# A change to a kernel

A Trainium2 kernel in raw Bass. Each change is traced through the code before it is run; then its result is given, and at the end why.

## The inputs

From the reference program:

~~~python
D_MODEL = 1024
BATCH = 1
SEQ = 1024
DEPTH = 1
POOL_WINDOWS = (2, 4, 8, 16)
POOL_GROUPS = len(POOL_WINDOWS)
POOL_WIDTH = D_MODEL
POOL_GROUP_DIM = POOL_WIDTH // POOL_GROUPS
SSM_EXPAND = 2
SSM_INNER = SSM_EXPAND * D_MODEL
SSM_HEAD_DIM = 64
SSM_HEADS = SSM_INNER // SSM_HEAD_DIM
SSM_GROUPS = 8
SSM_HEADS_PER_GROUP = SSM_HEADS // SSM_GROUPS
SSM_STATE = 128
SSM_CONV = 4
SSM_CHUNK = 128
SSM_CONV_DIM = SSM_INNER + 2 * SSM_GROUPS * SSM_STATE
SSM_NORM_GROUP = SSM_INNER // SSM_GROUPS
N_BRANCHES = 2
SPLITS = (
    POOL_WIDTH,
    POOL_WIDTH + SSM_INNER,
    POOL_WIDTH + SSM_INNER + SSM_CONV_DIM,
    POOL_WIDTH + SSM_INNER + SSM_CONV_DIM + SSM_HEADS,
    POOL_WIDTH + SSM_INNER + SSM_CONV_DIM + SSM_HEADS + D_MODEL,
)
IN_COLS = POOL_WIDTH + SSM_INNER + SSM_CONV_DIM + SSM_HEADS + N_BRANCHES * D_MODEL
PEER_HEADS = 8
PEER_KEYS = 128
PEER_EXPERTS = PEER_KEYS * PEER_KEYS
PEER_QUERY = 256
PEER_HALF = PEER_QUERY // 2
PEER_TOPK = 16
def setup_inputs(seed: int = 0) -> dict:
    key = jax.random.key(seed)
    ks = jax.random.split(key, 20)
    f32 = jnp.float32
    nrm = lambda k, shape, scale: jax.random.normal(k, shape, f32) * scale
    dt0 = jnp.exp(jax.random.uniform(ks[6], (DEPTH, SSM_HEADS), f32)
                  * (math.log(0.1) - math.log(0.001)) + math.log(0.001))
    return {
        "x": nrm(ks[0], (BATCH, SEQ, D_MODEL), 1.0),
        "w_in": nrm(ks[1], (DEPTH, D_MODEL, IN_COLS), D_MODEL ** -0.5),
        "pool_w": nrm(ks[2], (DEPTH, POOL_GROUPS, POOL_GROUP_DIM, POOL_GROUP_DIM), POOL_GROUP_DIM ** -0.5),
        "pool_scale": 1.0 + nrm(ks[3], (DEPTH, POOL_WIDTH), 0.02),
        "conv_w": nrm(ks[4], (DEPTH, SSM_CONV, SSM_CONV_DIM), SSM_CONV ** -0.5),
        "conv_b": nrm(ks[5], (DEPTH, SSM_CONV_DIM), 0.02),
        "dt_bias": dt0 + jnp.log(-jnp.expm1(-dt0)),
        "a_log": jnp.log(jax.random.uniform(ks[7], (DEPTH, SSM_HEADS), f32, 1.0, 16.0)),
        "d_skip": 1.0 + nrm(ks[8], (DEPTH, SSM_HEADS), 0.02),
        "ssm_norm_w": 1.0 + nrm(ks[9], (DEPTH, SSM_INNER), 0.02),
        "ssm_out": nrm(ks[10], (DEPTH, SSM_INNER, D_MODEL), SSM_INNER ** -0.5),
        "w_out": nrm(ks[11], (DEPTH, D_MODEL, D_MODEL), D_MODEL ** -0.5 * DN_BETA),
        "ln1_g": 1.0 + nrm(ks[12], (DEPTH, D_MODEL), 0.02),
        "ln1_b": nrm(ks[13], (DEPTH, D_MODEL), 0.02),
        "w_q": nrm(ks[14], (DEPTH, D_MODEL, PEER_HEADS * PEER_QUERY), D_MODEL ** -0.5),
        "sub_keys": nrm(ks[15], (DEPTH, 2, PEER_KEYS, PEER_HALF), PEER_HALF ** -0.5),
        "expert_u": nrm(ks[16], (DEPTH, PEER_EXPERTS, D_MODEL), D_MODEL ** -0.5),
        "expert_v": nrm(ks[17], (DEPTH, PEER_EXPERTS, D_MODEL), DN_BETA),
        "ln2_g": 1.0 + nrm(ks[18], (DEPTH, D_MODEL), 0.02),
        "ln2_b": nrm(ks[19], (DEPTH, D_MODEL), 0.02),
    }
def setup_inputs(seed=0):
    import zlib
    import numpy as np
    out = dict(_drawn_inputs(seed))
    spreads = {}
    factors = {'pool_scale': 3.237, 'd_skip': 3.517, 'ssm_norm_w': 2.791, 'ln2_g': 2.907, 'ln2_b': 2.842}
    for name, (base, spread) in spreads.items():
        noise = np.random.default_rng([zlib.crc32(name.encode()), seed]).standard_normal(out[name].shape)
        drawn = base * np.exp(spread * noise) if base else spread * noise
        out[name] = __import__('jax').numpy.asarray(drawn.astype(out[name].dtype))
    for name, factor in factors.items():
        out[name] = (out[name] * factor).astype(out[name].dtype)
    return out
~~~

## The kernel

This version passes the check below. Parts that the changes do not touch are left out, as marked.

~~~python
from contextlib import ExitStack
import concourse.bass as bass
from concourse import mybir
ALU = mybir.AluOpType
ACT = mybir.ActivationFunctionType
AX = mybir.AxisListType
F32 = mybir.dt.float32
U32 = mybir.dt.uint32
BF16 = mybir.dt.bfloat16
ds = bass.ds
P = 128
SEQ = 1024
D = 1024
KD = D // P
T = 256
NT = T // P
CHUNK = (1, 1, 2, 2, 2)
NC = len(CHUNK)
TILES = SEQ // P
FIRST = [sum(CHUNK[:c]) for c in range(NC + 1)]
WINDOWS = (2, 4, 8, 16)
HALO = 16
INNER = 2 * D
HEADS = 32
HD = 64
GROUPS = 8
HG = HEADS // GROUPS
GW = HG * HD
TAPS = 4
PH = 8
KEYS = 128
TOPK = 16
UNITS = NT * PH
CANDIDATES = ((1, 0, 0, 8), (1, 1, 0, 4), (0, 0, 2, 6), (0, 1, 2, 2),
              (1, 0, 8, 8), (1, 1, 4, 4), (0, 0, 8, 8), (0, 1, 4, 4), (1, 2, 2, 3), (0, 2, 3, 2), (1, 3, 3, 1))
FIRST_CAND = sum(n for _, _, _, n in CANDIDATES[:4])
NCAND = sum(n for _, _, _, n in CANDIDATES)
ALPHA = 2.0 ** 0.25
EPS = 1e-5
NEG = -1e30
LOWEST = -3.4028234663852886e38
RING = 4
AJ = 4
BA, BC, BW, BD = 8 * AJ, 12, 4, 8
BLOCKS = BA + BC + BW + BD
MA, MC, MW, MD = 12, 8, 4, 8
TA, TW, TD = 12, 4, 8
ROWS = 12
DIAGS = 8
LEAD = 28
PAIRED = 800
GROUP = 4
LEAD2 = 7
WIDE = 10
AHEAD = 5
TILE = PH * TOPK
PAIRS = TILES * TILE
WIDTHS = ((128, 28, 16, 42, 24), (40, 6, 6, 12, 12), (88, 16, 10, 34, 32), (124, 26, 16, 40, 38), (128, 28, 16, 42, 42))
EARLY = 24
BEGIN = [EARLY + sum(map(sum, WIDTHS[1:c])) - (0 if c else sum(WIDTHS[0])) for c in range(NC)]
END = EARLY + sum(map(sum, WIDTHS[1:]))
PA, PC, PW, PD = 32, 7, 16, 42
ATC = AJ * PA
ATW = ATC + 4 * PC
ATD = ATW + PW
EDGES = (0, ATC, ATW, ATD, ATD + PD, ATD + 2 * PD)
def step(c, off):
    stage = max(n for n in range(5) if EDGES[n] <= max(off, 0))
    length = EDGES[stage + 1] - EDGES[stage]
    return BEGIN[c] + sum(WIDTHS[c][:stage]) + (off - EDGES[stage]) * WIDTHS[c][stage] // length
def position(p):
    c = max(c for c in range(NC) if BEGIN[c] <= p)
    at = p - BEGIN[c]
    for stage, width in enumerate(WIDTHS[c]):
        if at < width:
            return c, EDGES[stage] + at * (EDGES[stage + 1] - EDGES[stage]) // width
        at -= width
def step_of_v(q):
    if q >= PAIRED:
        return q + LEAD2
    return min(q + LEAD, PAIRED)
DECAYS = (7, 8, 10, 11)
CONV = (0, 1, 3, 4)
FILL = 3
def made_main(c, m):
    if CHUNK[c] == NT:
        return True
    if m < AJ * MA:
        return m % MA not in DECAYS[2:]
    return not AJ * MA + MC + 2 <= m < AJ * MA + MC + 4
def made_turn(c, m):
    if m < AJ * TA:
        return not (c < FILL and m % TA in CONV or CHUNK[c] < NT and m % TA in (6, 9))
    return CHUNK[c] == NT or not AJ * TA + 2 <= m < AJ * TA + 4
def ordinals(made, n):
    table, total = [], 0
    for c in range(NC):
        table.append([])
        for m in range(n):
            table[c].append(total)
            total += made(c, m)
    return table + [[total]]
MAIN_AT = ordinals(made_main, AJ * MA + MC + MW + MD)
TURN_AT = ordinals(made_turn, AJ * TA + TW + TD)
def where(q):
    tile = q // TILE
    c = max(c for c in range(NC) if FIRST[c] <= tile)
    return c, tile - FIRST[c], q // TOPK - FIRST[c] * PH
def share_of_pe(p):
    if p >= END:
        return 0.6
    c, off = position(p)
    if off < ATC:
        return SHARES[c][0] if off % PA >= 19 else 0.0
    if off < ATW:
        return 0.0
    if off < ATD:
        return SHARES[c][1]
    return SHARES[c][2] if off < ATD + 30 else SHARES[c][3]
SHARES = ((0.0, 0.0, 0.0, 0.0), (0.0, 0.4, 0.75, 1.0), (0.0, 0.4, 0.75, 1.0), (0.4, 0.4, 0.75, 1.0), (0.4, 0.4, 0.75, 1.0))
def assign_rows():
    on_pe, due = [], 0.0
    for q in range(PAIRS):
        due += share_of_pe(step_of_v(q))
        edge = not 4 <= q % TILE < TILE - 3
        on_pe.append(due >= 1 and not edge)
        if on_pe[-1]:
            due -= 1
        elif edge:
            due = min(due, 1.0)
    order, count = [], {True: 0, False: 0}
    at = 0
    for p in range(PAIRED + 1):
        steps = [(0, p)] if p < PAIRED else []
        while at < PAIRED and step_of_v(at) == p:
            steps.append((1, at))
            at += 1
        for table, q in steps:
            by_pe = table == 1 and on_pe[q]
            count[by_pe] += 1
            order.append((table, q, by_pe, count[by_pe]))
    pairs = []
    for q in range(PAIRED, PAIRS):
        count[on_pe[q]] += 1
        pairs.append((q, on_pe[q], count[on_pe[q]]))
    return on_pe, order, pairs
ON_PE, ORDER, BOTH = assign_rows()
PLACE = {(table, q): n for n, (table, q, _, _) in enumerate(ORDER)}
PE_ORDER = [q for q in range(PAIRS) if ON_PE[q]]
PE_NUMBER = {q: n for n, q in enumerate(PE_ORDER)}
def build(nc, x, xt, wblocks, wdt, poolw, pscale, convw, convb, dtb, alog, dskip, normw,
          ln1g, ln1b, ln2g, ln2b, subkt, eu, ev, euv, out):
    with ExitStack() as ctx:
        def sb(name, shape, dt=F32):
            return ctx.enter_context(nc.sbuf_tensor(name, shape, dt))
        def pb(name):
            return ctx.enter_context(nc.psum_tensor(name, [P, 512], F32))
        def sem(name):
            return ctx.enter_context(nc.semaphore(name))
        main = pb("main0"), pb("main1")
        turn = pb("turn0"), pb("turn1")
        ybank = pb("ybank")
        stbank = pb("stbank")
        vbank = pb("vbank0"), pb("vbank1")
        ring = [sb(f"ring{r}", [P, KD, 256]) for r in range(RING)]
        xT = sb("xT", [P, KD, T])
        pw = sb("pw", [P, 2, 256])
        wdt_s = sb("wdt_s", [P, KD, HEADS])
        subk = sb("subk", [P, 2, KEYS])
        lng2, lnb2 = sb("lng2", [P, D]), sb("lnb2", [P, D])
        cw = sb("cw", [P, AJ * 4 * 2, TAPS])
        cbias = sb("cbias", [P, AJ * 4 * 2])
        psc = sb("psc", [P, KD])
        nw = sb("nw", [P, INNER // P])
        dtb_s, a_s = sb("dtb_s", [P, HEADS]), sb("a_s", [P, HEADS])
        dsk = sb("dsk", [P, INNER // P])
        ddiag = sb("ddiag", [P, 4, P])
        eps = sb("eps", [P, 1])
# ... lines 179 to 195 left out
        BT, CT = sb("BT", [P, 2, T]), sb("CT", [P, 2, T])
# ... lines 197 to 213 left out
        NTH = NT * HEADS
# ... lines 215 to 241 left out
        hb = [sb(f"hb{b}", [P, NT, D]) for b in range(2)]
# ... lines 243 to 247 left out
        hdot, hgel, hact = (sb(n, [P, 2, TOPK]) for n in ("hdot", "hgel", "hact"))
# ... lines 249 to 254 left out
        BOTHS = len(both)
# ... lines 256 to 265 left out
        xt_ready = sem("xt_ready")
        pw_ready = sem("pw_ready")
        xres_ready = sem("xres_ready")
        main_free = sem("main_free")
        w_made = sem("w_made")
        turn_ready = sem("turn_ready")
        turn_free = sem("turn_free")
        conv_raw = sem("conv_raw")
        conv_first, conv_sum, conv_out = sem("conv_first"), sem("conv_sum"), sem("conv_out")
        pool_raw, pool_done = sem("pool_raw"), sem("pool_done")
        dt_proj, dt_abs, dt_exp, dt_u, dt_ln = (sem(n) for n in ("dt_proj", "dt_abs", "dt_exp", "dt_u", "dt_ln"))
        adt_ready, acum_ready, dec_in, dec_ready = (sem(n) for n in ("adt_ready", "acum_ready", "dec_in", "dec_ready"))
        adtc_ready = sem("adtc_ready")
        l_ready = sem("l_ready")
        m_done = sem("m_done")
        y_ready, y_free, st_ready, st_used = sem("y_ready"), sem("y_free"), sem("st_ready"), sem("st_used")
        ddiag_ready, gated = sem("ddiag_ready"), sem("gated")
        rms_sqrt, rms_rstd = sem("rms_sqrt"), sem("rms_rstd")
        yn_ready = sem("yn_ready")
        pair_merged = sem("pair_merged")
        ln1_var, ln1_std, h_ready = sem("ln1_var"), sem("ln1_std"), sem("h_ready")
        topk_done = sem("topk_done")
        sm_in, sm_exp = sem("sm_in"), sem("sm_exp")
        idx_ready = sem("idx_ready")
        row_ready = [sem(f"row_ready{r}") for r in range(ROWS)]
        both_ready = [sem(f"both_ready{r}") for r in range(BOTHS)]
        dot_done = sem("dot_done")
        row_free, row_free_pe = sem("row_free"), sem("row_free_pe")
        hact_ready, vdiag_ready, vsum_read = sem("hact_ready"), sem("vdiag_ready"), sem("vsum_read")
        gelu_ready = sem("gelu_ready")
        ln2_var, ln2_std, out_ready, out_done = (sem(n) for n in ("ln2_var", "ln2_std", "out_ready", "out_done"))
        BANKS = 2
        TURNED = 10
        STATE = 1
        NCONST = 10
        def spread(ap, n):
            s = list(ap.shape)
            return ap.unsqueeze(len(s)).to_broadcast(s + [n])
        def heads(table, t, j, gg):
            return table[:, ds(t * HEADS + j * 2 * HG + gg * HG, HG)]
        def weave(slots, front, per_slot=1, after=0, rest=True):
            for n, _ in enumerate(slots):
                if n >= after:
                    for _ in range(per_slot):
                        next(front, None)
            if rest:
                for _ in front:
                    pass
        def mains(c, m):
            return MAIN_AT[c + m // len(MAIN_AT[0])][m % len(MAIN_AT[0])]
        def turns(c, m):
            return TURN_AT[c + m // len(TURN_AT[0])][m % len(TURN_AT[0])]
        def scans(c, j, s):
            return 2 * AJ * FIRST[c] + 2 * CHUNK[c] * j + s
        def emptied(eng, c, m):
            eng.wait_ge(main_free, mains(c, m) + BANKS)
        def unturned(eng, c, m):
            eng.wait_ge(turn_free, turns(c, m) + BANKS)
        def conv_tile(n):
            return (xs[:, 0:2, :], xs[:, 2:4, :], BT, CT)[n]
        def place(c, x):
            return lambda off: step(c, x + off)
        def row(table, q):
            if q >= PAIRED:
                n = q - PAIRED
                return both[n % BOTHS][:, table * D:(table + 1) * D], both_ready[n % BOTHS], (n // BOTHS + 1) * 16
            n = PLACE[table, q]
            return rows[n % ROWS], row_ready[n % ROWS], (n // ROWS + 1) * 16
        def number(table, q):
            if q >= PAIRED:
                return BOTH[q - PAIRED][2]
            return ORDER[PLACE[table, q]][3]
        def groups_before(q):
            return q // TOPK if q < PAIRED else PAIRED // TOPK + (q - PAIRED) // GROUP
        def rows_of_pe(q):
            return sum(ON_PE[:q])
        block = ctx.enter_context(nc.Block())
        @block.sync
        def _(sp):
            def load_blocks(c, b):
                for r in range(RING):
                    sp.wait_ge(block_done, c * BLOCKS + b + r + 1)
                    sp.dma_start(ring[r][:, :, :], wblocks[ds(b + r, 1), :, :].rearrange("o p (k n) -> (o p) k n", k=KD)
                                 ).then_inc(w_ready[r], 16)
                    if c == 0 and b == 0 and r == 1:
                        load_constants()
            def load_constants():
                for dst_, src in ((wdt_s[:, :, :], wdt), (dtb_s[:, :], dtb.to_broadcast([P, HEADS])),
                                  (a_s[:, :], alog.to_broadcast([P, HEADS])), (cw[:, :, :], convw),
                                  (cbias[:, :], convb), (psc[:, :], pscale), (nw[:, :], normw),
                                  (dsk[:, :], dskip), (subk[:, :, :], subkt),
                                  (lng2[:, :], ln2g.to_broadcast([P, D]))):
                    sp.dma_start(dst_, src).then_inc(const_dma, 16)
            def load_xt(c):
                sp.dma_start(xT[:, :, 0:CHUNK[c] * P], xt[:, :, ds(FIRST[c] * P, CHUNK[c] * P)]).then_inc(xt_ready, 16)
            def superchunk(c):
                for j in range(AJ):
# ... lines 363 to 372 left out
                sp.wait_ge(turn_ready, turns(c, AJ * TA) + TURNED)
                sp.dma_start(xres[:, 0:CHUNK[c], :], x[ds(FIRST[c] * P, CHUNK[c] * P), :].rearrange("(t p) d -> p t d", p=P)).then_inc(xres_ready, 16)
                sp.dma_start(lng1, ln1g.to_broadcast([P, D])).then_inc(xres_ready, 16)
                sp.dma_start(lnb1, ln1b.to_broadcast([P, D])).then_inc(xres_ready, 16)
# ... lines 377 to 379 left out
            def rest(c):
                for m in range(2):
                    load_blocks(c, BA + 16 + m * 4)
# ... lines 383 to 390 left out
        def _(pool):
# ... lines 392 to 402 left out
            pool.iota(iota[:, :], pattern=[[1, NCAND]], base=0, channel_multiplier=0,
                      allow_small_or_imprecise_dtypes=True).then_inc(const_made, 1)
            for w in range(4):
                pool.iota(pfix[:, w, :], pattern=[[1, 16]], base=1, channel_multiplier=0,
                          allow_small_or_imprecise_dtypes=True).then_inc(const_made, 1)
            for n, (table, q, _, _) in enumerate(ORDER):
                (c, _, u), k = where(q), q % TOPK
# ... lines 410 to 412 left out
                if n >= ROWS:
                    _, _, by_pe, number_ = ORDER[n - ROWS]
                    pool.wait_ge(row_free_pe if by_pe else row_free, number_)
                pool.indirect_dma_start(rows[r], None, (eu, ev)[table],
                                        bass.IndirectOffsetOnAxis(ap=idx[c % 2][:, u, k:k + 1], axis=0)
                                        ).then_inc(row_ready[r], 16)
            for n, (q, _, _) in enumerate(BOTH):
                (c, _, u), k = where(q), q % TOPK
                r = n % BOTHS
                if n == 0:
                    pool.wait_ge(block_done, NC * BLOCKS + RING)
                    pool.wait_ge(idx_ready, NC * 2)
                if n == WIDE:
                    pool.wait_ge(row_free, sum(not by_pe for _, _, by_pe, _ in ORDER))
                    pool.wait_ge(row_free_pe, sum(by_pe for _, _, by_pe, _ in ORDER))
                if n >= BOTHS:
                    _, by_pe, number_ = BOTH[n - BOTHS]
                    pool.wait_ge(row_free_pe if by_pe else row_free, number_)
                pool.indirect_dma_start(both[r], None, euv,
                                        bass.IndirectOffsetOnAxis(ap=idx[c % 2][:, u, k:k + 1], axis=0)
                                        ).then_inc(both_ready[r], 16)
        @block.tensor
        def _(pe):
            def block_in(c, turns, n):
                pe.wait_ge(w_ready[n % RING], (c * (BLOCKS // RING) + turns + n // RING + 1) * 16)
                return ring[n % RING]
            def bank(c, m, n):
                pe.wait_ge(main_free, mains(c, m + n) + 1)
                return main[mains(c, m + n) % BANKS]
            def turn_bank(c, m, n):
                pe.wait_ge(turn_free, turns(c, m + n) + 1)
                return turn[turns(c, m + n) % BANKS]
            def channels(c, dst_, w, src):
                tc = CHUNK[c] * P
                for ct in range(2):
                    for k in range(KD):
                        last = pe.matmul(dst_[:, ct * tc:(ct + 1) * tc], w[:, k, ct * P:(ct + 1) * P], src[:, k, 0:tc],
                                         start=(k == 0), stop=(k == KD - 1))
                return last
            def tokens(c, dst_, w, src):
                for t in range(CHUNK[c]):
                    for k in range(KD):
                        last = pe.matmul(dst_[:, t * 256:(t + 1) * 256], src[:, k, t * P:(t + 1) * P], w[:, k, :],
                                         start=(k == 0), stop=(k == KD - 1))
                return last
            def dt_product(c):
                pe.wait_ge(xt_ready, (c + 1) * 16)
                pe.wait_ge(st_used, scans(c, 0, 0) + STATE)
                for t in range(CHUNK[c]):
                    for k in range(KD):
                        last = pe.matmul(stbank[:, 256 + t * HEADS:256 + (t + 1) * HEADS], xT[:, k, t * P:(t + 1) * P],
                                         wdt_s[:, k, :], start=(k == 0), stop=(k == KD - 1))
                last.then_inc(dt_proj, 1)
            def dt_sums(c):
                pe.wait_ge(adt_ready, c + 1)
                nth = CHUNK[c] * HEADS
                pe.matmul(stbank[:, 320:320 + nth], upper[:, :], adt[:, 0:nth], start=True, stop=True)
                pe.matmul(stbank[:, 384:384 + nth], ones[:, :], adt[:, 0:nth], start=True, stop=True).then_inc(acum_ready, 1)
            def scan_scores(c, j, s):
                t, gg = s // 2, s % 2
                lbank = bank(c, j * MA, DECAYS[s])
                pe.matmul(lbank[:, :], ident_short[:, :], mask4, start=True, stop=False,
                          skip_group_check=True)
                for h in range(HG):
                    last = pe.matmul(lbank[:, h * P:(h + 1) * P],
                                     adtc[:, t, gg * HG + h:gg * HG + h + 1].to_broadcast([P, P]), upper[:, :],
                                     start=False, stop=(h == HG - 1), skip_group_check=True)
                last.then_inc(l_ready, 1)
            def scan_outputs(c, j, s):
                t, gg = s // 2, s % 2
                n = scans(c, j, s)
                pe.wait_ge(m_done, n + 3)
                pe.wait_ge(y_free, n + 1)
                if s >= 2:
                    pe.wait_ge(st_used, n - 1 + STATE)
                if s == 0:
                    pe.wait_ge(ddiag_ready, c * AJ + j + 1)
                pe.matmul(ybank[:, GW:2 * GW], CT[:, gg, t * P:(t + 1) * P],
                          state[:, ds(j * 2 * GW + gg * GW, GW)], start=True, stop=False, skip_group_check=True)
                for ct in range(2):
                    pe.matmul(ybank[:, ct * P:(ct + 1) * P], xs[:, 2 * gg + ct, t * P:(t + 1) * P],
                              ddiag[:, 2 * gg + ct, :], start=False, stop=False, skip_group_check=True)
                for h in range(HG):
                    last = pe.matmul(ybank[:, h * HD:(h + 1) * HD], mm[:, s % 2, h, :],
                                     xd[:, s % 2, h * HD:(h + 1) * HD], start=False, stop=(h == HG - 1),
                                     skip_group_check=True)
                last.then_inc(y_ready, 1)
                pe.wait_ge(st_used, n + STATE)
                pe.matmul(stbank[:, 0:GW], btok[:, t, gg * P:(gg + 1) * P], xdd[:, s % 2, :],
                          start=True, stop=True).then_inc(st_ready, 1)
            def convolve(c, j, n):
                pe.wait_ge(conv_raw, (c - FILL) * 4 * AJ + j * 4 + n + 1)
                dst_ = turn_bank(c, j * TA, CONV[n])
                tc = CHUNK[c] * P
                for ct in range(2):
                    for k in range(TAPS):
                        last = pe.matmul(dst_[:, ct * tc:(ct + 1) * tc], cdiag[:, ct, k, :], craw[:, n % 2, ct, k:k + tc],
                                         start=(k == 0), stop=(k == TAPS - 1))
                last.then_inc(turn_ready, 1)
# ... lines 512 to 525 left out
            def until(p):
                nonlocal at
                while at < PAIRS and step_of_v(at) < p:
                    if ON_PE[at]:
                        sum_row(at)
                    at += 1
            def front_a1(c, j, blocks):
                o = place(c, j * PA)
                tc = CHUNK[c] * P
                for n in blocks:
                    until(o((0, 2, 4, 6, 9, 13, 16)[n]))
                    w = block_in(c, j * (8 // RING), n)
                    dst_ = bank(c, j * MA, n)
                    (tokens if n == 6 else channels)(c, dst_, w, xT).then_inc(block_done, 1)
                    if n >= 3 and c >= FILL:
                        convolve(c, j, n - 3)
# ... lines 542 to 550 left out
            def front_a2(c, j):
# ... lines 552 to 571 left out
                                            BT[:, ct, t * P:(t + 1) * P], ident[:, :])
                last.then_inc(turn_ready, 1)
                for t in range(nt):
                    dst_ = turn_bank(c, j * TA, 8 + t)
                    for gg in range(2):
                        last = pe.matmul(dst_[:, gg * P:(gg + 1) * P], BT[:, gg, t * P:(t + 1) * P],
                                         CT[:, gg, t * P:(t + 1) * P], start=True, stop=True)
                    last.then_inc(turn_ready, 1)
                pe.wait_ge(adtc_ready, c * AJ + j + 1)
                unturned(pe, c, j * TA + 8)
                scan_scores(c, j, 0)
                for s in range(2 * nt):
                    if s < 2 * nt - 1:
                        scan_scores(c, j, s + 1)
                    until(o((22, 25, 28, 30)[s]))
                    scan_outputs(c, j, s)
                    if s == 0:
                        w = block_in(c, j * (8 // RING), 7)
                        tokens(c, bank(c, j * MA, 9), w, xT).then_inc(block_done, 1)
            def front_a3(c, j):
                until(step(c, (j + 1) * PA + 3))
                pe.wait_ge(yn_ready, c * AJ + j + 1)
                for gg in range(2):
                    dst_ = turn_bank(c, j * TA, 10 + gg)
                    for ct in range(2):
                        for t in range(CHUNK[c]):
                            last = pe.transpose(dst_[:, (ct * CHUNK[c] + t) * P:(ct * CHUNK[c] + t + 1) * P],
                                                yg[:, t, gg * GW + ct * P:gg * GW + (ct + 1) * P], ident[:, :])
                    last.then_inc(turn_ready, 1)
            def front_pair(c, q):
                o = place(c, ATC + q * PC)
# ... lines 603 to 618 left out
            def front_w(c):
                o = place(c, ATW)
                pe.wait_ge(pair_merged, (c + 1) * 4)
                for t in range(CHUNK[c]):
# ... lines 623 to 631 left out
                    if t == CHUNK[c] - 1:
                        pe.wait_ge(w_made, 2 * FIRST[c + 1])
                        pe.sem_inc(block_done, BW)
                until(o(8))
# ... lines 636 to 638 left out
                for t in range(CHUNK[c]):
                    until(o(10 + 4 * t))
                    pe.wait_ge(h_ready, FIRST[c] + t + 1)
                    for half in range(2):
                        dst_ = turn_bank(c, AJ * TA, 2 * t + half)
# ... lines 644 to 648 left out
                def query(i, hh):
                    w = block_in(c, (BA + BC + BW) // RING + i, hh)
                    dst_ = bank(c, AJ * MA + MC + MW + i * 4, hh)
                    channels(c, dst_, w, hT).then_inc(block_done, 1)
                def score(i, hh):
                    emptied(pe, c, AJ * MA + MC + MW + i * 4 + hh + 1)
                    dst_ = turn_bank(c, AJ * TA + TW + i * 4, hh)
                    for t in range(CHUNK[c]):
                        for side in range(2):
                            n = t * 2 + side
                            last = pe.matmul(dst_[:, n * KEYS:(n + 1) * KEYS], qT[:, hh % 2, side, t * P:(t + 1) * P],
                                             subk[:, side, :], start=True, stop=True)
                    last.then_inc(turn_ready, 1)
# ... lines 662 to 726 left out
        def _(act):
            def filled(c, blocks, m):
                act.wait_ge(block_done, c * BLOCKS + blocks + RING)
                return main[mains(c, m) % BANKS]
            def turned(c, m, n):
                act.wait_ge(turn_ready, turns(c, m + n) + 1 + TURNED)
                return turn[turns(c, m + n) % BANKS]
# ... lines 734 to 748 left out
            def conv_weights(c, j, n):
                if c < FILL:
                    return
                for ct in range(2):
                    for k in range(TAPS):
                        last = act.activation(cdiag[:, ct, k, :], ident[:, :], ACT.Copy,
                                              scale=cw[:, ds(j * 8 + n * 2 + ct, 1), k:k + 1].rearrange("p a b -> p (a b)"))
                last.then_inc(conv_raw, 1)
            def raw_conv(c, j, n):
# ... lines 758 to 767 left out
                act.drain()
                last = act.copy(tail, craw[:, n % 2, :, tc:tc + 3])
                if c < FILL:
                    last.then_inc(conv_first, 1)
            def front_dt(c, part):
                nth = CHUNK[c] * HEADS
                if part == 0:
                    act.wait_ge(dt_abs, c + 1)
                    act.activation(dte[:, 0:nth], dte[:, 0:nth], ACT.Exp).then_inc(dt_exp, 1)
                elif part == 1:
                    act.wait_ge(dt_u, c + 1)
                    act.activation(dtl[:, 0:nth], dtu[:, 0:nth], ACT.Ln).then_inc(dt_ln, 1)
                else:
                    act.wait_ge(dec_in, c + 1)
                    act.activation(dst[:, 0:nth], dst[:, 0:nth], ACT.Exp)
                    act.activation(eacum[:, 0:nth], stbank[:, 320:320 + nth], ACT.Exp)
                    act.activation(cdec[:, 0:nth], stbank[:, 384:384 + nth], ACT.Exp).then_inc(dec_ready, 1)
            at = 0
            def gelu(q, n):
                b, k = q // TOPK % 2, q % TOPK
                if q >= PAIRED:
                    act.wait_ge(dot_done, q + n - PAIRED)
                else:
                    act.wait_ge(row_free, number(0, q + n - 1))
                act.activation(hgel[:, b, k:k + n], hdot[:, b, k:k + n], ACT.Gelu).then_inc(gelu_ready, 1)
            def diagonal(q):
                n, g = PE_NUMBER[q], q // TOPK
                act.wait_ge(hact_ready, groups_before(q) + 1)
                if n >= DIAGS:
                    act.wait_ge(row_free_pe, n - DIAGS + 1)
                act.activation(vdiag[:, n % DIAGS, :], ident[:, :], ACT.Copy,
                               scale=hact[:, g % 2, q % TOPK:q % TOPK + 1]).then_inc(vdiag_ready, 1)
            def tile_std(t):
                act.wait_ge(ln2_var, t + 1)
                act.activation(pstd[:, :], pstd[:, :], ACT.Sqrt).then_inc(ln2_std, 1)
            def tile_out(t):
                act.wait_ge(out_ready, t + 1)
                act.dma_start(out[ds(t * P, P), :], acc[t % 2][:, :]).then_inc(out_done, 16)
            def until(p):
                nonlocal at
                for o in range(at, p):
                    g, k = divmod(o - 18, TOPK)
                    if k == 0 and 0 <= g < PAIRED // TOPK - 1:
                        gelu(g * TOPK, TOPK)
                    if o < PAIRED:
                        if 0 <= o + AHEAD - LEAD and ON_PE[o + AHEAD - LEAD]:
                            diagonal(o + AHEAD - LEAD)
                    elif o == PAIRED:
                        gelu(PAIRED - TOPK, TOPK)
                        for q in range(PAIRED + AHEAD - LEAD, PAIRED):
                            if ON_PE[q]:
                                diagonal(q)
                    else:
                        if o % GROUP == 0 and o <= PAIRS:
                            gelu(o - GROUP, GROUP)
                        if PAIRED <= o + 1 - LEAD2 < PAIRS and ON_PE[o + 1 - LEAD2]:
                            diagonal(o + 1 - LEAD2)
                    for t in range(TILES):
                        if o == step_of_v((t + 1) * TILE - 1) + 4:
                            tile_std(t)
                        if o == step_of_v((t + 1) * TILE - 1) + 9:
                            tile_out(t)
                at = max(at, p)
            def front_a1(c, j):
# ... lines 832 to 835 left out
                tail = ptail[:, ds(j * 2, 2), :]
                act.copy(praw[:, :, HALO:HALO + tc], src).then_inc(main_free, 1)
                act.copy(praw[:, :, 0:HALO], tail)
                act.drain()
                act.copy(tail, praw[:, :, tc:tc + HALO]).then_inc(pool_raw, 1)
                until(o(4))
                src = filled(c, j * 8 + 2, j * MA + 1)[:, 0:2 * tc].rearrange("p (a t) -> p a t", a=2)
# ... lines 843 to 858 left out
            def silu_z(c, j, g):
                nt = CHUNK[c]
                src = filled(c, j * 8 + 7 + g, j * MA + 6 + 3 * g)[:, 0:nt * GW].rearrange("p (t n) -> p t n", t=nt)
                act.activation(zs[:, 0:nt, g * GW:(g + 1) * GW], src, ACT.Silu).then_inc(main_free, 1)
            def front_a2(c, j):
# ... lines 864 to 884 left out
                for t in range(nt):
                    act.copy(xtok[:, t, :], turned(c, j * TA, 5 + t)[:, :]).then_inc(turn_free, 1)
                act.copy(btok[:, 0:nt, :], turned(c, j * TA, 7)[:, 0:nt * 256].rearrange("p (t n) -> p t n", t=nt)
                         ).then_inc(turn_free, 1)
# ... lines 889 to 892 left out
            def decays(c, j, s):
                n = scans(c, j, s)
                act.wait_ge(l_ready, n + 1)
                act.wait_ge(m_done, n + 1)
                t, gg = s // 2, s % 2
                lbank = main[mains(c, j * MA + DECAYS[s]) % BANKS]
                for h in range(HG):
                    last = act.activation(lexp[:, s % 2, h, :], lbank[:, h * P:(h + 1) * P], ACT.Exp,
                                          bias=nacum[:, ds(t * HEADS + j * 2 * HG + gg * HG + h, 1)])
                last.then_inc(main_free, 1)
# ... lines 903 to 923 left out
            def turned_y(c, j):
                tc = CHUNK[c] * P
                for gg in range(2):
                    src = turned(c, j * TA, 10 + gg)
                    for ct in range(2):
                        k = j * 4 + gg * 2 + ct
                        last = act.activation(yT[:, ds(k, 1), 0:tc], src[:, ct * tc:(ct + 1) * tc].unsqueeze(1), ACT.Copy,
                                              scale=nw[:, ds(k, 1)])
                    last.then_inc(turn_free, 1)
            def front_pair(c, q):
# ... lines 934 to 943 left out
                flat = mm[:, q % 2, :, :].rearrange("p a b -> p (a b)")[:, 0:n]
                act.copy(flat, filled(c, BA + 3 * q + 3, AJ * MA + 2 * q + 1)[:, 0:n]).then_inc(main_free, 1)
            def front_w(c):
                o = place(c, ATW)
                if c >= 2:
                    act.wait_ge(row_free, number(0, FIRST[c - 1] * TILE - 1))
                for t in range(CHUNK[c]):
                    for half in range(2):
                        until(o(3 + 4 * t + half))
                        act.wait_ge(w_made, 2 * (FIRST[c] + t) + half + 1)
                        src = main[mains(c, AJ * MA + MC + 2 * t + half) % BANKS]
                        act.copy(hb[c % 2][:, t, half * 512:(half + 1) * 512], src[:, :]).then_inc(main_free, 1)
                    until(o((6, 11)[t]))
                    act.wait_ge(ln1_var, FIRST[c] + t + 1)
                    act.activation(lstd[:, t:t + 1], lstd[:, t:t + 1], ACT.Sqrt).then_inc(ln1_std, 1)
                for t in range(CHUNK[c]):
                    until(o((12, 15)[t]))
                    for half in range(2):
                        src = turned(c, AJ * TA, 2 * t + half)[:, :].rearrange("p (k l) -> p k l", k=4)
                        act.copy(hT[:, 4 * half:4 * half + 4, t * P:(t + 1) * P], src).then_inc(turn_free, 1)
            def front_d(c):
                def query(i, hh):
                    tc = CHUNK[c] * P
                    src = filled(c, BA + BC + BW + i * 4 + hh + 1, AJ * MA + MC + MW + i * 4 + hh
                                 )[:, 0:2 * tc].rearrange("p (a t) -> p a t", a=2)
                    act.copy(qT[:, hh % 2, :, 0:tc], src).then_inc(main_free, 1)
                def score(i, hh):
                    n = 2 * CHUNK[c]
                    src = turned(c, AJ * TA + TW + i * 4, hh)[:, 0:n * KEYS].rearrange("p (a n) -> p a n", a=n)
                    act.wait_ge(topk_done, c * PH + i * 4 + hh + 1)
                    act.copy(ssb[:, hh % 2, 0:n, :], src).then_inc(turn_free, 1)
                def exps(i):
                    act.wait_ge(sm_in, c * 2 + i + 1)
                    all_ = bex[:, 0:4 * CHUNK[c], :]
                    act.activation(all_, all_, ACT.Exp).then_inc(sm_exp, 1)
                o = place(c, ATD)
                for part in range(2):
                    until(o(1 + part))
                    if c + 1 < NC:
                        front_dt(c + 1, part)
                query(0, 0)
                until(o(3))
                if c + 1 < NC:
                    front_dt(c + 1, 2)
                score(0, 0)
                until(o(5))
                query(0, 1)
                until(o(7))
                query(0, 2)
                until(o(8))
                score(0, 1)
                until(o(10))
                query(0, 3)
                until(o(12))
                score(0, 2)
                until(o(15))
                score(0, 3)
                until(o(35))
                exps(0)
                o = place(c, ATD + PD)
                until(o(-6))
                query(1, 0)
# ... lines 1006 to 1038 left out
        def _(dve):
            def front_dt(c):
                nt = CHUNK[c]
                nth = nt * HEADS
                v, e, u, l, dt, ad, na, de = (a[:, 0:nth] for a in (dtv, dte, dtu, dtl, dt_, adt, nacum, dst))
                dve.wait_ge(dt_proj, c + 1)
                dve.tensor_tensor(v.rearrange("p (t h) -> p t h", t=nt),
                                  stbank[:, 256:256 + nth].rearrange("p (t h) -> p t h", t=nt),
                                  dtb_s[:, :].unsqueeze(1).to_broadcast([P, nt, HEADS]), ALU.add)
                dve.drain()
                dve.tensor_scalar(u, v, -1.0, None, ALU.mult)
                dve.drain()
                dve.tensor_tensor(e, v, u, ALU.min).then_inc(dt_abs, 1)
                yield
                dve.wait_ge(dt_exp, c + 1)
                dve.tensor_scalar(u, e, 1.0, None, ALU.add).then_inc(dt_u, 1)
                dve.drain()
                dve.tensor_scalar(dt, u, -1.0, None, ALU.add)
                dve.reciprocal(ad, u)
                dve.drain()
                dve.tensor_tensor(e, e, dt, ALU.subtract)
                dve.drain()
                dve.tensor_tensor(e, e, ad, ALU.mult)
                dve.drain()
                yield
                dve.wait_ge(dt_ln, c + 1)
                dve.tensor_tensor(l, l, e, ALU.add)
                dve.drain()
                dve.scalar_tensor_tensor(out=dt, in0=v, scalar=0.0, in1=l, op0=ALU.max, op1=ALU.add)
                dve.drain()
                dve.tensor_tensor(ad.rearrange("p (t h) -> p t h", t=nt), dt.rearrange("p (t h) -> p t h", t=nt),
                                  a_s[:, :].unsqueeze(1).to_broadcast([P, nt, HEADS]), ALU.mult).then_inc(adt_ready, 1)
                yield
                dve.wait_ge(acum_ready, c + 1)
                dve.tensor_scalar(na, stbank[:, 320:320 + nth], -1.0, None, ALU.mult)
                dve.drain()
                dve.tensor_tensor(de, stbank[:, 384:384 + nth], na, ALU.add).then_inc(dec_in, 1)
                yield
                dve.wait_ge(dec_ready, c + 1)
                dve.tensor_tensor(de, de, dt, ALU.mult)
                dve.drain()
            def pooling(c, j, first):
                dve.wait_ge(pool_raw, c * AJ + j + 1)
                tc = CHUNK[c] * P
                E = HALO + tc
# ... lines 1084 to 1118 left out
            def merge_pool(c, j):
                unturned(dve, c, j * TA + 3)
                tc = CHUNK[c] * P
                dve.tensor_tensor(merged[:, ds(j * 2, 2), 0:tc], asb[:, :, 0:tc], gps[:, :, 0:tc], ALU.mult)
                for t in range(CHUNK[c]):
                    last = dve.tensor_copy(adtc[:, t, :], adt[:, ds(t * HEADS + j * 2 * HG, 2 * HG)])
                last.then_inc(adtc_ready, 1)
                yield
# ... lines 1127 to 1139 left out
            def scan_post(c, j, s):
# ... lines 1141 to 1150 left out
                dve.drain()
                dve.tensor_tensor(yt1[:, :], yt1[:, :], ybank[:, 0:GW], ALU.add).then_inc(y_free, 1)
                dve.wait_ge(st_ready, n + 1)
                dve.tensor_tensor(st, st, stbank[:, 0:GW], ALU.add).then_inc(st_used, 1)
                yield
                dve.drain()
# ... lines 1157 to 1161 left out
            def rms_scale(c, j):
                steps = 2 * CHUNK[c]
                yield
                dve.wait_ge(rms_sqrt, c * AJ + j + 1)
                dve.reciprocal(rmsr[:, 0:steps], rms[:, 0:steps]).then_inc(rms_rstd, 1)
                yield
            def scan(c, j):
                unturned(dve, c, j * TA + 8)
                yield from scan_pre(c, j, 0)
                steps = 2 * CHUNK[c]
                for s in range(steps):
                    if s < steps - 1:
                        yield from scan_pre(c, j, s + 1)
                    yield from scan_post(c, j, s)
                yield from rms_scale(c, j)
            def front_pair(c, q):
                tc = CHUNK[c] * P
                g, m = (a[:, q % 2, :, :].rearrange("p a b -> p (a b)")[:, 0:2 * tc].rearrange("p (a t) -> p a t", a=2)
                        for a in (lexp, mm))
                dst_ = merged[:, 2 * q:2 * q + 2, 0:tc]
                emptied(dve, c, AJ * MA + 2 * q + 2)
                dve.tensor_tensor(m, m, g, ALU.mult)
                dve.drain()
                dve.tensor_tensor(dst_, dst_, m, ALU.add).then_inc(pair_merged, 1)
                yield
            def front_w(c):
                for t in range(CHUNK[c]):
# ... lines 1189 to 1199 left out
                    dve.drain()
                    dve.tensor_scalar(lstd[:, t:t + 1], mv[:, t, 1:2], EPS, None, ALU.add).then_inc(ln1_var, 1)
                    yield
                    dve.wait_ge(ln1_std, FIRST[c] + t + 1)
                    dve.reciprocal(lrst[:, t:t + 1], lstd[:, t:t + 1])
                    dve.drain()
# ... lines 1206 to 1208 left out
                    dve.scalar_tensor_tensor(out=h, in0=h, scalar=lrst[:, t:t + 1], in1=lnb1, op0=ALU.mult, op1=ALU.add
                                             ).then_inc(h_ready, 1)
                    if t == CHUNK[c] - 1:
                        dve.drain()
# ... lines 1213 to 1272 left out
            def pick(u, units, k, n):
                shape = [P, units, 8, n]
                wide = picked[:, 0:units * 8 * n].rearrange("p (u k n) -> p u k n", u=units, k=8)
                number_ = iota[:, 0:n].unsqueeze(1).unsqueeze(1).to_broadcast(shape)
                at_ = posf[:, u:u + units, k:k + 8].unsqueeze(3).to_broadcast(shape)
                expert = candi[:, u:u + units, 0:n].unsqueeze(2).to_broadcast(shape)
                dve.tensor_tensor(wide, number_, at_, ALU.is_equal)
                dve.drain()
                dve.tensor_tensor(wide, wide, expert, ALU.mult)
                dve.drain()
                dve.tensor_reduce(self_[:, u:u + units, k:k + 8], wide, AX.X, ALU.add)
                dve.drain()
# ... lines 1285 to 1302 left out
                    dve.tensor_tensor(gate[c % 2][:, to, :], bex[:, t:n_u:nt, :],
                                      spread(sums.rearrange("p (h t) -> p h t", t=nt)[:, :, t], TOPK), ALU.mult)
                last.then_inc(idx_ready, 1)
                dve.drain()
                yield
            def front_d(c, i):
                for hh in range(4):
                    yield from side_topk(c, i, hh)
                yield from candidates(c)
                yield from choose(c, i)
            def dot(p):
                g, k = divmod(p, TOPK)
                c, t, _ = where(p)
                r, ready, landed = row(0, p)
                dve.wait_ge(ready, landed)
                last = dve.tensor_tensor_reduce(r, r, hb[c % 2][:, t, :], 1.0, 0.0, ALU.mult, ALU.add, hdot[:, g % 2, k:k + 1])
                last.then_inc(dot_done if p >= PAIRED else row_free, 1)
            def weights(q, n):
                g, k = divmod(q, TOPK)
                b = g % 2
                c, _, u = where(q)
                dve.wait_ge(gelu_ready, groups_before(q) + 1)
                dve.tensor_tensor(hact[:, b:b + 1, k:k + n], hgel[:, b:b + 1, k:k + n],
                                  gate[c % 2][:, ds(u, 1), k:k + n], ALU.mult).then_inc(hact_ready, 1)
            summed = weighed = 0
            def sum_row(q):
                nonlocal summed, weighed
                g, k = divmod(q, TOPK)
                a = acc[q // TILE % 2][:, :]
                r, ready, landed = row(1, q)
                if weighed <= groups_before(q):
                    weighed = groups_before(q) + 1
                    dve.wait_ge(hact_ready, weighed)
                if q % TILE:
                    dve.wait_ge(row_free, summed)
                dve.wait_ge(ready, landed)
                dve.scalar_tensor_tensor(out=a, in0=r, scalar=hact[:, g % 2, k:k + 1],
                                         in1=a, op0=ALU.mult, op1=ALU.add).then_inc(row_free, 1)
                summed = number(1, q)
            def start_tile(t):
                c, at, _ = where(t * TILE)
                h = hb[c % 2][:, at, :]
                dve.wait_ge(out_done, max(t, 1) * 16)
                dve.tensor_scalar(acc[t % 2][:, :], h, ALPHA, None, ALU.mult)
                dve.drain()
            def finish_tile(t):
                a = acc[t % 2][:, :]
                dve.wait_ge(row_free_pe, rows_of_pe((t + 1) * TILE))
                dve.wait_ge(row_free, summed)
                for half in range(2):
                    o = a[:, half * 512:(half + 1) * 512]
# ... lines 1354 to 1361 left out
                dve.drain()
                dve.tensor_scalar(pstd[:, :], pmv[:, 1:2], EPS, None, ALU.add).then_inc(ln2_var, 1)
                yield
                yield
# ... lines 1366 to 1400 left out
            def until(p):
                nonlocal at
                for o in range(at, p):
                    pair(o)
                at = max(at, p)
            def weave(p, front, steps):
                nonlocal at
                start, done = at, 0
                for o in range(start, p):
                    pair(o)
                    while done * (p - start) < (o + 1 - start) * steps:
                        next(front, None)
                        done += 1
                at = max(at, p)
                for _ in front:
                    pass
# ... lines 1417 to 1475 left out
_OUT = (1, SEQ, D)
def kernel(**inputs):
# ... lines 1478 to 1484 left out
    def blk(w, col):
        return w[:, col:col + 256].reshape(KD, P, 256).transpose(1, 0, 2).reshape(P, KD * 256)
# ... lines 1487 to 1496 left out
    def by_block(v):
        v = v.reshape(-1, 4096)
        cols = []
        for j in range(AJ):
            for c0 in (512 * j, 512 * j + 256, INNER + 256 * j, INNER + D + 256 * j):
                cols += [v[:, c0:c0 + P], v[:, c0 + P:c0 + 2 * P]]
        return np.stack(cols, 0).transpose(2, 0, 1)
# ... lines 1504 to 1523 left out
    args = [nc.dram_tensor(k, v.shape, mybir.dt.from_np(v.dtype), kind="ExternalInput").ap() for k, v in arrays.items()]
    args.append(nc.dram_tensor("h_out", (SEQ, D), F32, kind="ExternalOutput").ap())
# ... lines 1526 to 1529 left out
~~~

## The check

Each version is built for the chip and then run in the instruction-level simulator with its race detector on. The run must end, and the outputs must be finite and agree with the reference within bounds. A version can fail by a data race, a semaphore race, a deadlock, NaN or inf, wrong values, a read of memory that it has not written, or a refusal by the build. The simulator fills memory that was never written with NaN and refuses most reads of bytes that still belong to an earlier tile.

## Change 1, to the kernel above

~~~diff
--- before.py
+++ after.py
@@ -144,6 +144,21 @@
         count[on_pe[q]] += 1
         pairs.append((q, on_pe[q], count[on_pe[q]]))
     return on_pe, order, pairs
+SETTLE = 6
+def spans_of_bank():
+    found = []
+    for c in range(NC):
+        p = step(c, ATD + 8) if c else 0
+        end = BEGIN[c + 1] if c + 1 < NC else PAIRED
+        first = True
+        while p < end:
+            stop = min(end, (p // TILE + 1) * TILE)
+            if stop - p > SETTLE:
+                found.append((c, first, p, stop))
+                first = False
+            p = stop + SETTLE
+    return found
+BANKED = spans_of_bank()
 ON_PE, ORDER, BOTH = assign_rows()
 PLACE = {(table, q): n for n, (table, q, _, _) in enumerate(ORDER)}
 PE_ORDER = [q for q in range(PAIRS) if ON_PE[q]]
@@ -159,8 +174,8 @@
             return ctx.enter_context(nc.semaphore(name))
         main = pb("main0"), pb("main1")
         turn = pb("turn0"), pb("turn1")
-        ybank = pb("ybank")
-        stbank = pb("stbank")
+        hbank = ctx.enter_context(nc.psum_tensor("hbank", [P, D], F32))
+        ybank, stbank = hbank[:, 0:512], hbank[:, 512:1024]
         vbank = pb("vbank0"), pb("vbank1")
         ring = [sb(f"ring{r}", [P, KD, 256]) for r in range(RING)]
         xT = sb("xT", [P, KD, T])
@@ -278,6 +293,7 @@
         adtc_ready = sem("adtc_ready")
         l_ready = sem("l_ready")
         m_done = sem("m_done")
+        h_banked = sem("h_banked")
         y_ready, y_free, st_ready, st_used = sem("y_ready"), sem("y_free"), sem("st_ready"), sem("st_used")
         ddiag_ready, gated = sem("ddiag_ready"), sem("gated")
         rms_sqrt, rms_rstd = sem("rms_sqrt"), sem("rms_rstd")
@@ -584,6 +600,8 @@
                     if s < 2 * nt - 1:
                         scan_scores(c, j, s + 1)
                     until(o((22, 25, 28, 30)[s]))
+                    if c and j == 0 and s == 0:
+                        pe.wait_ge(row_free, number(0, BEGIN[c] - 1))
                     scan_outputs(c, j, s)
                     if s == 0:
                         w = block_in(c, j * (8 // RING), 7)
@@ -783,6 +801,19 @@
                     act.activation(eacum[:, 0:nth], stbank[:, 320:320 + nth], ACT.Exp)
                     act.activation(cdec[:, 0:nth], stbank[:, 384:384 + nth], ACT.Exp).then_inc(dec_ready, 1)
             at = 0
+            def bank_h(n):
+                c, first, p, _ = BANKED[n]
+                of, t, _ = where(p)
+                act.wait_ge(h_ready, p // TILE + 1)
+                if first:
+                    act.wait_ge(y_free, 2 * AJ * (FIRST[c] + CHUNK[c]) + 1)
+                    act.wait_ge(st_used, 2 * AJ * (FIRST[c] + CHUNK[c]) + STATE)
+                    act.drain()
+                else:
+                    act.wait_ge(row_free, number(0, BANKED[n - 1][3] - 1))
+                for half in range(2):
+                    last = act.copy(hbank[:, half * 512:(half + 1) * 512], hb[of % 2][:, t, half * 512:(half + 1) * 512])
+                last.then_inc(h_banked, 1)
             def gelu(q, n):
                 b, k = q // TOPK % 2, q % TOPK
                 if q >= PAIRED:
@@ -806,6 +837,9 @@
             def until(p):
                 nonlocal at
                 for o in range(at, p):
+                    for n, (_, first, begin, _) in enumerate(BANKED):
+                        if not first and o == begin - SETTLE + 1:
+                            bank_h(n)
                     g, k = divmod(o - 18, TOPK)
                     if k == 0 and 0 <= g < PAIRED // TOPK - 1:
                         gelu(g * TOPK, TOPK)
@@ -985,6 +1019,9 @@
                 until(o(3))
                 if c + 1 < NC:
                     front_dt(c + 1, 2)
+                for n, (of, first, _, _) in enumerate(BANKED):
+                    if of == c and first:
+                        bank_h(n)
                 score(0, 0)
                 until(o(5))
                 query(0, 1)
@@ -1315,7 +1352,13 @@
                 c, t, _ = where(p)
                 r, ready, landed = row(0, p)
                 dve.wait_ge(ready, landed)
-                last = dve.tensor_tensor_reduce(r, r, hb[c % 2][:, t, :], 1.0, 0.0, ALU.mult, ALU.add, hdot[:, g % 2, k:k + 1])
+                h = hb[c % 2][:, t, :]
+                for n, (_, _, first, stop) in enumerate(BANKED):
+                    if p == first:
+                        dve.wait_ge(h_banked, n + 1)
+                    if first <= p < stop:
+                        h = hbank[:, :]
+                last = dve.tensor_tensor_reduce(r, r, h, 1.0, 0.0, ALU.mult, ALU.add, hdot[:, g % 2, k:k + 1])
                 last.then_inc(dot_done if p >= PAIRED else row_free, 1)
             def weights(q, n):
                 g, k = divmod(q, TOPK)
~~~

### Trace

1. Hunks in order.
   - `spans_of_bank`, `SETTLE = 6`: a table of dot ranges, `BANKED`.
   - `hbank` [P, 1024] fp32 replaces the two separate tensors. `ybank` and `stbank` become its two halves.
   - New semaphore `h_banked`.
   - PE `front_a2`: a `row_free` wait before the first `scan_outputs` of chunks 1 to 4.
   - ACT `bank_h(n)`: two copies from `hb` into `hbank`.
   - ACT `until`: calls it for spans that are not first.
   - ACT `front_d`: calls it for first spans, after `front_dt(c + 1, 2)`.
   - DVE `dot`: reads `hbank` inside a span, after a wait on `h_banked`.

2. The table by hand. The width sums are 238, 76, 180, 244, 256, so `BEGIN` = -214, 24, 100, 280, 524. `EDGES` = 0, 128, 156, 172, 214, 256, and `FIRST` = 0, 1, 2, 4, 6, 8. The starts `step(c, 180)` are: c=0 forced to 0; c=1 24+52+2=78; c=2 100+114+6=220; c=3 280+166+7=453; c=4 524+172+8=704. Spans:
   - 0: (0, first, 0–24)
   - 1: (1, first, 78–100)
   - 2: (2, first, 220–256)
   - 3: (2, later, 262–280)
   - 4: (3, first, 453–512); the remainder 518–524 has length 6, which is not above 6
   - 5: (4, first, 704–768)
   - 6: (4, later, 774–800)

   No span crosses a multiple of 128, so one row of h serves each span.

3. Is the source tile right? `where(220)` gives tile 1, chunk 1, t=0, so `hb[1][:,0]`. `where(262)` gives tile 2, chunk 2, `hb[0][:,0]`. `where(704)` gives tile 5, chunk 3, t=1. The dot computes the same indices from its own p, so the values agree, and fp32 to fp32 Copy keeps them. The wait `h_ready >= p // TILE + 1` covers the write of `h` ending in `.then_inc(h_ready, 1)`: for span 6 it asks 7, met by chunk 4's first tile.

4. Space and legality. PSUM was 2+2+1+1+2 = 8 banks and still is, with `hbank` on two. Each matmul output stays in one half: `ybank[:, 0:512]` is one 2 KiB bank. ACT writes fp32, 512 columns at a time. The DVE dot takes `r` from SBUF and `h` from PSUM, one PSUM input, as the Trainium skill's PSUM page allows, and its advanced page says that one instruction may read several banks. SBUF does not grow.

5. Are the last scan's uses over before a first copy? `scan_post` ends its ybank read with `y_free` and its stbank read with `st_used`. Before scan n, PE waits `y_free >= n + 1`, so one increment comes ahead of the scans. Through chunk c the count is 8·(FIRST[c]+CHUNK[c])+1: 9, 17, 33, 49, 65. `bank_h` asks exactly these, and `STATE` = 1 gives the same for `st_used`. At c=4, 64 scans plus one make 65, which is reachable.

6. The stbank columns 256–447 also carry the dt products of chunk c+1. ACT runs `front_dt(c + 1, 2)` first, which waits `dec_in >= c + 2`. DVE read columns 256 and on before `dt_abs`, and 320 and 384 before or at `dec_in`. PE wrote them before `acum_ready`. ACT's own reads (`eacum`, `cdec`) are followed by `act.drain()` in `bank_h`. So no PE, DVE or ACT use of that data is left when the copy starts.

7. Who overwrites `hbank` next? PE touches ybank and stbank in chunk c+1 first at `scan_outputs(c, 0, 0)`. The new wait there asks `number(0, BEGIN[c] - 1)`: dots 23, 99, 279, 523. Each is at or after the last banked dot of its chunk (23, 99, 279, 511). DVE is strict FIFO and the increment fires on completion, so all banked reads are over. `dt_product` of a later chunk belongs after those scans through its `st_used` wait. After chunk 4 no scan follows, and the printed V sums are not on these banks.

8. Do the ACT writes disturb accumulation bits? The PSUM page says ScalarE writes neither set nor clear them. The next ybank matmul is `start=True` on columns GW to 2GW, which clears the whole bank, so the following `start=False` into 0–GW overwrites. stbank's matmul has `start=True` as well.

9. Later spans. Span 3 is copied at ACT o=257 after `row_free >= number(0, 255)`; dots 256–261 read `hb`, dot 262 waits `h_banked >= 4`. Span 6 is copied at o=769 after dot 767, and dot 774 waits 7. ACT's call order is 0, 1, 2, 3, 4, 5, 6: in chunk 2 the first call is at o(3)=216, before 257. The counts therefore name the right copy. `h_banked` has one incrementing engine and `row_free` is raised by DVE only, so no semaphore race arises.

10. `hb` reuse: `front_w(2)` on ACT waits `number(0, 127)` before writing `hb[0]`. Dot 127 follows dot 78, which waited on the copy. Span 5 reads `hb[1]`, whose last filling is chunk 3's. Span 6 reads `hb[0]` of chunk 4. Nothing is overwritten early.

11. Can DVE wait on ACT while ACT waits on DVE? First spans: ACT copies after until(o(3)) at positions 76, 216, 448, 699, against dots 78, 220, 453, 704. Earlier ACT work waits on dots at least two positions back. The risk is `dec_in`: DVE must issue the fourth segment of `front_dt` before dot 78 in chunk 1. The DVE driver (lines 1417 to 1475) is left out. ACT's parts sit at o(1), o(2), o(3) and the span begins at o(8), so the placement is consistent, though not proved by printed lines. For c=0 the copy is near position -39, long before dot 0.

12. Later span 3: ACT reaches o=257 in an until of the second half. On the pattern of the first half, the `score` before it would wait only for the top-k two back, due on DVE well ahead of off 18; the second half's lines are left out. The existing `gelu` at o=258 sits at almost the same place. Span 6 at o=769 has off 31 and dot 774 off 36.

13. PE's new wait: dot 23 against a PE position of 24+6=30; the DVE scan consuming `y_ready` comes after dot 23 at such positions. Dot 23 needs chunk 0's indices and `hbank` filled from chunk 0's `hb`, and nothing from PE's chunk 1 scan. No cycle appears.

14. Weighing: the riskiest access is the ACT copy into stbank beside the next chunk's dt data, closed by the `dec_in` wait inside `front_dt(c + 1, 2)` plus `act.drain()`. PE's return is closed by the `row_free` wait. The residue is a possible hang at dot 78 if the unseen DVE weave issues `dec_in` later. The forecast is that the version passes.

Verdict before the run: it passes the check (chance of passing: 76 in 100).

### Result

The version passed the check. It also gave the right result on a Trainium2 chip.

## Why change 1 passed

A near version deadlocked:

~~~text
DeadlockException: Deadlock detected!
simulate(): machine quiescent with 15 timeline(s) still parked — deadlock:
  Core 0: DVE waits for ACT, ACT waits for DVE.
  Core 0: DVE is stuck at I-21313 (TensorTensor, kernel.py:1368): gelu_ready (Sem186) is 0 and must be >= 1. ACT I-19992 (Activation, kernel.py:823) would add 1, but comes 1793 instructions after I-17708, whe
~~~

From that version to this one:

~~~diff
--- before.py
+++ after.py
@@ -838,6 +838,6 @@
                 nonlocal at
                 for o in range(at, p):
-                    for n, (_, first, p, _) in enumerate(BANKED):
-                        if not first and o == p - SETTLE + 1:
+                    for n, (_, first, begin, _) in enumerate(BANKED):
+                        if not first and o == begin - SETTLE + 1:
                             bank_h(n)
                     g, k = divmod(o - 18, TOPK)
~~~

The riskiest place is bookkeeping: the new loop inside ACT's `until(p)` must leave the parameter `p` alone, because the function ends with `at = max(at, p)`. Here the loop target is `begin`, so `at` moves only to the position asked for, and every `gelu`, `diagonal` and copy is emitted in its turn.

The near version unpacked the span start into `p`. `range(at, p)` was already fixed, but after the first non-empty call `p` held the start of the last entry, 774, so `at` became 774. Later calls up to that position emitted nothing, and the early gelus that had not yet been reached were lost. The message fits: `gelu_ready` is 0 where DVE needs 1, and the ACT increment comes 1793 instructions after the one where ACT is stuck. What ACT itself waits for is cut off in the message. The rule is Python name rebinding, from the code.

The memory order holds as well. The first copy waits for `y_free`, `st_used` and, through `front_dt(c + 1, 2)`, `dec_in`. PE returns only after `pe.wait_ge(row_free, number(0, BEGIN[c] - 1))`. A later copy waits for the previous span's last dot.

The trace in hindsight. Steps 5 to 7 decided it: the scan counts 9, 17, 33, 49 and 65, the `dec_in` order, and dots 23, 99, 279 and 523 before PE returns all recount correctly. Steps 11 and 12 rested on the left-out DVE driver and the second half of `front_d`. The pass settles both for the simulator: no hang at dot 78, and none around the copy at position 257. The chip run gave the right result too. The trace recounted positions 257 and 769 but did not ask whether the new loop's names clash with `p` or `at`, which is where the near version failed.

To carry over. When a loop is added inside a Python emitter that keeps a cursor, check that its unpacked names do not rebind a parameter used after the loop, such as `p` in `at = max(at, p)`. A skipped emission can show up as a cross-engine deadlock.
